# A change to a kernel

A Trainium2 kernel in raw Bass. Each change is traced through the code before it is run; then its result is given, and at the end why.

## The inputs

From the reference program:

~~~python
D_MODEL = 1024
BATCH = 1
SEQ = 512
DEPTH = 1
HEAD_DIM = 64
D_MIX = D_MODEL
N_FOX = (3 * D_MIX // 8) // HEAD_DIM
N_MOBA = (3 * D_MIX // 8) // HEAD_DIM
D_FOX = N_FOX * HEAD_DIM
D_MOBA = N_MOBA * HEAD_DIM
D_LRU = D_MIX - D_FOX - D_MOBA
LRU_GROUP = HEAD_DIM
N_LRU_GROUPS = D_LRU // LRU_GROUP
N_OUT_HEADS = D_MIX // HEAD_DIM
Q_BLOCK = 128
MOBA_BLOCK = 256
MOBA_TOPK = 3
MOBA_Q_CHUNK = 64
CONV_WIDTH = 4
LRU_C = 8.0
D_FF = -(-8 * D_MODEL // (3 * 256)) * 256
ALPHA = (2 * DEPTH) ** 0.25
BETA = (8 * DEPTH) ** -0.25
LN_EPS = 1e-5
RMS_EPS = 1e-6
NEG = -1e30
IN_SIZES = [D_FOX, D_FOX, D_FOX, N_FOX,
            D_MOBA, D_MOBA, D_MOBA,
            D_LRU, D_LRU]
N_IN = sum(IN_SIZES)
IN_SPLITS = [int(s) for s in np.cumsum(IN_SIZES)[:-1]]
kernel_name = "hymba_fox_moba_rglru_deepnorm"
~~~

The reference program's inputs, by name, type and shape:

~~~text
x: float32 [1, 512, 1024]
w_in: float32 [1, 1024, 2822]
b_fgate: float32 [1, 6]
conv_w: float32 [1, 4, 256]
conv_b: float32 [1, 256]
w_rgate: float32 [1, 4, 64, 64]
b_rgate: float32 [1, 256]
w_igate: float32 [1, 4, 64, 64]
b_igate: float32 [1, 256]
lru_lambda: float32 [1, 256]
out_norm_g: float32 [1, 1024]
w_out: float32 [1, 1024, 1024]
ln1_g: float32 [1, 1024]
ln1_b: float32 [1, 1024]
w_ffn_gate: float32 [1, 1024, 2816]
w_ffn_up: float32 [1, 1024, 2816]
w_ffn_down: float32 [1, 2816, 1024]
ln2_g: float32 [1, 1024]
ln2_b: float32 [1, 1024]
~~~

## The kernel

This version passes the check below. Parts that the changes do not touch are left out, as marked.

~~~python
import math
from contextlib import ExitStack
import concourse.bass as bass
from concourse import mybir
def hymba_layer(nc, x, w_in, b_fgate, conv_w, conv_b, w_rgate, b_rgate, w_igate, b_igate, lru_lambda,
                out_norm_g, w_out, ln1_g, ln1_b, w_ffn_gate, w_ffn_up, w_ffn_down, ln2_g, ln2_b, out):
    F32 = mybir.dt.float32
    F32R = mybir.dt.float32r
    ALU = mybir.AluOpType
    ACT = mybir.ActivationFunctionType
    P = 128
    _, S, D = x.shape
    DC = D // P
    ST = S // P
    NFOX = b_fgate.shape[1]
    DH = w_rgate.shape[2]
    DLRU = conv_b.shape[1]
    DFOX = NFOX * DH
    DMOBA = D - DLRU - DFOX
    F = w_ffn_gate.shape[2]
    FT = F // P
    CW = conv_w.shape[1]
    H2 = S
    PAIRS = (DFOX + DMOBA) // P
    FOXP = DFOX // P
    MOBAP = DMOBA // P
    LT = DLRU // P
    YT = D // P
    ALPHA = 2 ** 0.25
    SCALE = 1.0 / math.sqrt(DH)
    BIG = 1e30
    LRU_C = 8.0
    LN_EPS = 1e-5
    RMS_EPS = 1e-6
    BN = 512
    C_FQ, C_FK, C_FV, C_FF = 0, DFOX, 2 * DFOX, 3 * DFOX
    C_MQ = C_FF + NFOX
    C_MK = C_MQ + DMOBA
    C_MV = C_MK + DMOBA
    C_LX = C_MV + DMOBA
    C_LG = C_LX + DLRU
    U_FF = 2 * LT
    U_QKV = U_FF + 1
    U_OUT = U_QKV + 3 * PAIRS
    U_FFN = U_OUT + YT
    U_DOWN = U_FFN + 2 * FT
    SLOTS = 4
# ... lines 48 to 54 left out
    NORMS = YT
# ... lines 56 to 58 left out
    common = ctx.enter_context(ExitStack())
    def sb(stack, name, shape, dt=F32):
        return stack.enter_context(nc.sbuf_tensor(name, shape, dt))
    def sem(name):
        return ctx.enter_context(nc.semaphore(name))
    raw = sb(common, "raw", [P, SLOTS, D])
    w_hi = sb(common, "w_hi", [P, SLOTS, D], F32R)
    w_lo = sb(common, "w_lo", [P, SLOTS, D], F32R)
    a_hi = sb(common, "a_hi", [P, DC, S], F32R)
    a_lo = sb(common, "a_lo", [P, DC, S], F32R)
    x_nat = sb(common, "x_nat", [P, ST, D])
    gb = sb(common, "gb", [P, 2, D])
    ident = sb(common, "ident", [P, P])
    stats = sb(common, "stats", [P, 2, D // BN, 6])
    mv = sb(common, "mv", [P, 2, 2])
    eps = sb(common, "eps", [P, 2])
    rstd_ln = sb(common, "rstd_ln", [P, 2])
    mix = ExitStack()
    q_hi = sb(mix, "q_hi", [P, 2, S], F32R)
    q_lo = sb(mix, "q_lo", [P, 2, S], F32R)
    k_hi = sb(mix, "k_hi", [P, 2, S], F32R)
# ... lines 80 to 109 left out
    PT_STRIDE = S - P
    PT_COLS = (ST - 1) * PT_STRIDE + S
# ... lines 112 to 125 left out
    def fg(k):
        return gb[0:NFOX, k // 2, k % 2 * S:(k % 2 + 1) * S] if k < 4 else yn[0:NFOX, YT + 3 - k, :]
    psum = ctx.enter_context(nc.psum_tensor("psum", [P, 8, H2], F32))
    B_SCORE, B_TRANS, B_OUT = 2, 4, 6
# ... lines 130 to 141 left out
    w_hi_done = sem("w_hi_done")
    w_lo_done = sem("w_lo_done")
    unit_used = sem("unit_used")
# ... lines 145 to 184 left out
    rows_mixed = sem("rows_mixed")
    sum_done = sem("sum_done")
    x1_done = sem("x1_done")
    x1_tr = sem("x1_tr")
    x1_hi_done = sem("x1_hi_done")
    x1_lo_done = sem("x1_lo_done")
# ... lines 191 to 197 left out
    var_done = sem("var_done")
    var_log = sem("var_log")
    rstd_ln_done = sem("rstd_ln_done")
    out_ready = sem("out_ready")
    out_stored = [sem("out_stored0"), sem("out_stored1")]
    rows_down = sem("rows_down")
    dve_step = sem("dve_step")
# ... lines 205 to 208 left out
    out_v = out[0].rearrange("(t p) d -> p t d", p=P)
    def f32(ap):
        return ap.bitcast(F32)
    def unit(u):
        return u % SLOTS
    def score_no(p, i, h):
        return (p * ST + i) * 2 + h + 1
    def by_key(buf, h, i):
        row = buf[:, h, i * P:(i + 1) * P]
        return bass.AP(row.tensor, row.offset, [row.ap[0], [PT_STRIDE, i + 1], [1, P]])
    def blocks(bank, n):
        return psum[:, bank, 0:n * P].rearrange("p (j c) -> p j c", c=P)
    def heads(part):
        return vv[:, :, :, part * DH:(part + 1) * DH]
    def v_blocks():
        return psum[:, B_TRANS, :].rearrange("p (t h c) -> p t h c", t=ST, h=2)
    def wait_y(eng, n):
        if n < LT:
            eng.wait_ge(lru_done, n + 1)
        else:
            eng.wait_ge(half_added, 2 * (n - LT) + 2)
    R_CONV, R_CONVB, R_BR = 0, CW * LT, (CW + 1) * LT
    R_BI, R_LAM, R_G = R_BR + LT, R_BR + 2 * LT, R_BR + 3 * LT
    NPAR = R_G + YT
    PAR_DMAS = 7
    DOWN_TURNS = (FT - 6) // 4
    ATANH = [1.0 / (2 * n + 1) for n in range(1, 9)]
    block = ctx.enter_context(nc.Block())
    @block.sync
    def _(sp):
        def load(u, dst, src):
            if u >= SLOTS:
                sp.wait_ge(w_lo_done, u - SLOTS + 1)
            sp.dma_start(dst, src).then_inc(raw_in[unit(u)], 16)
        def by_chunk(u):
            return raw[:, unit(u), :].rearrange("p (c n) -> p c n", c=DC)
        W = D // ST
        for g in range(ST):
            sp.dma_start(x_nat[:, :, g * W:(g + 1) * W], x_v[:, :, g * W:(g + 1) * W]).then_inc(x_in[g], 16)
            if g == 0:
                load(0, by_chunk(0), w_in_v[:, :, proj_col[0]:proj_col[0] + P])
        for u in range(1, U_OUT):
            load(u, by_chunk(u), w_in_v[:, :, proj_col[u]:proj_col[u] + P])
        sp.wait_ge(fox_ready, 4)
        for i, v in enumerate((ln1_g, ln1_b)):
            sp.dma_start(gb[:, i, :], v[0].partition_broadcast(P)).then_inc(gb_in, 16)
        for n, m in enumerate(out_tiles):
            load(U_OUT + n, raw[:, unit(U_OUT + n), :], w_out[0, m * P:(m + 1) * P, :])
        with sp.Fori(0, FT // 2) as it:
            for k in range(4):
                u = U_FFN + k
                sp.wait_ge(w_lo_done, it * 4 + (u - SLOTS + 1))
                sp.dma_start(by_chunk(u), (gate_v, up_v)[k % 2][:, :, bass.ds(it * (2 * P) + (k // 2) * P, P)])\
                  .then_inc(raw_in[unit(u)], 16)
        for i, v in enumerate((ln2_g, ln2_b)):
            sp.wait_ge(x1_done, ST)
            sp.dma_start(gb[:, i, :], v[0].partition_broadcast(P)).then_inc(gb_in, 16)
        for f in range(FT):
            load(U_DOWN + f, raw[:, unit(U_DOWN + f), :], w_ffn_down[0, f * P:(f + 1) * P, :])
        for s in range(ST):
            sp.wait_ge(out_ready, s + 1)
            sp.dma_start(out_v[:, s, :], z[:, s % 2, :]).then_inc(out_stored[s % 2], 16)
        for b in range(2):
            sp.wait_ge(out_stored[b], 16 * (ST // 2))
    @block.gpsimd
    def _(pool):
        steps = [0]
        def settle(ins):
            steps[0] += 1
            ins.then_inc(pool_step, 1)
            pool.wait_ge(pool_step, steps[0])
        settle(nc.gpsimd.memset(ident[:, :], 0.0))
        nc.gpsimd.affine_select(out=ident[:, :], in_=ident[:, :], compare_op=ALU.not_equal, fill=1.0, base=0,
                                pattern=[[-1, P]], channel_multiplier=1).then_inc(ident_made, 1)
        settle(nc.gpsimd.memset(gate_w[:, :, :], 0.0))
        for g, w in enumerate((w_rgate, w_igate)):
            for t in range(LT):
                for b in range(2):
                    pool.dma_start(gate_w[b * DH:(b + 1) * DH, g * LT + t, b * DH:(b + 1) * DH],
                                   w[0, 2 * t + b, :, :]).then_inc(gate_in, 16)
        nc.gpsimd.memset(xb[:, :, 0:CW - 1], 0.0).then_inc(pad_made, 1)
        settle(nc.gpsimd.memset(eps[:, 0:1], RMS_EPS))
        settle(nc.gpsimd.memset(eps[:, 1:2], LN_EPS))
# ... lines 292 to 308 left out
        def add_times(dst, a, c, b):
            settle(nc.gpsimd.tensor_scalar(fg(0), a, c, None, ALU.add))
            settle(nc.gpsimd.tensor_tensor(dst, fg(0), b, ALU.mult))
        pool.wait_ge(logexp_done, 4)
        pool.wait_ge(ff_read, 1)
        settle(nc.gpsimd.tensor_scalar(fg(3), fg(1), 8.0 / 49, -24.0 / 49, ALU.mult, ALU.add))
        for _ in range(3):
# ... lines 316 to 323 left out
        settle(nc.gpsimd.tensor_scalar(fg(5), fg(5), 2.0, None, ALU.mult))
        nc.gpsimd.tensor_tensor(fg(0), fg(5), fg(2), ALU.add).then_inc(forget_log, 1)
        pool.wait_ge(forget_sum, 1)
        f_hi = f32(fox_k[0:NFOX, :])
        nc.gpsimd.tensor_copy(fox_k[0:NFOX, :], fg(1)).then_inc(fox_ready, 1)
        nc.gpsimd.tensor_copy(fox_g[64:64 + NFOX, :], fg(1)).then_inc(fox_ready, 1)
        pool.wait_ge(fox_ready, 2)
        nc.gpsimd.tensor_tensor(fox_k[32:32 + NFOX, :], fg(1), f_hi, ALU.subtract).then_inc(fox_ready, 1)
        nc.gpsimd.tensor_tensor(fox_g[96:96 + NFOX, :], fg(1), f_hi, ALU.subtract).then_inc(fox_ready, 1)
        pool.wait_ge(fox_ready, 4)
        for p in range(MOBAP, PAIRS):
            pool.wait_ge(scores, score_no(p - 1, ST - 1, 1))
            for h in range(2):
                head = 2 * (p - MOBAP) + h
                nc.gpsimd.tensor_scalar(fox_q[:, h, :], f32(fox_g[:, :]), onehot[:, head:head + 1], None, ALU.mult)\
                  .then_inc(fox_q_done, 1)
    @block.scalar
    def _(act):
        for src, r, n in ((conv_w[0].rearrange("j (t p) -> (j t) p", p=P), R_CONV, CW * LT),
                          (conv_b[0].rearrange("(t p) -> t p", p=P), R_CONVB, LT),
# ... lines 344 to 348 left out
        act.dma_start(bf[:, :], b_fgate[0].rearrange("(h a) -> h a", a=1)).then_inc(par_in, 16)
        def split_w(u, turn=0):
            act.wait_ge(raw_in[unit(u)], turn * 16 + 16 * (u // SLOTS + 1))
            if u >= SLOTS:
                act.wait_ge(unit_used, turn * 4 + (u - SLOTS + 1))
            nc.scalar.activation(w_hi[:, unit(u), :], raw[:, unit(u), :], ACT.Copy).then_inc(w_hi_done, 1)
        for c in range(DC):
            if c == 2:
                split_w(0)
            act.wait_ge(x_tr, c + 1)
            nc.scalar.activation(a_hi[:, c, :], psum[:, 2 + c % 6, :], ACT.Copy).then_inc(x_hi_done, 1)
        split_w(1)
        for t in range(LT):
            split_w(t + 2)
            act.wait_ge(unit_used, t + 1)
            nc.scalar.activation(xb[:, t, CW - 1:], psum[:, t % 2, :], ACT.Copy).then_inc(xb_done, 1)
        for t in range(LT):
            split_w(LT + t + 2)
            act.wait_ge(unit_used, LT + t + 1)
            nc.scalar.activation(lg[:, t, :], psum[:, (LT + t) % 2, :], ACT.Gelu_apprx_tanh).then_inc(gelu_done, 1)
        act.wait_ge(gates_mm, 1)
# ... lines 370 to 390 left out
        def q_high(p, u):
            act.wait_ge(unit_used, u + 1)
            nc.scalar.activation(q_hi[:, p % 2, :], psum[:, u % 2, :], ACT.Copy, scale=-SCALE).then_inc(q_hi_done, 1)
        def k_high(p, u):
            act.wait_ge(unit_used, u + 1)
            nc.scalar.activation(k_hi[:, p % 2, :], psum[:, u % 2, :], ACT.Copy).then_inc(k_hi_done, 1)
        def v_copy(p, u):
            act.wait_ge(unit_used, u + 1)
            if p >= 1:
                act.wait_ge(v_tr, p)
            nc.scalar.activation(vT[:, :], psum[:, u % 2, :], ACT.Copy).then_inc(vT_done, 1)
        def square(n):
            wait_y(act, n)
            if n >= 1:
                act.wait_ge(ms_mm, n)
            nc.scalar.activation(sq[:, :], yraw[:, n % 2, :], ACT.Square).then_inc(sq_done, 1)
# ... lines 407 to 413 left out
        def rstd_rows(n, s):
            k = n * ST + s
            act.wait_ge(var_done, k + 1)
            r = rstd_ln[:, s % 2:s % 2 + 1]
            nc.scalar.activation(r, mv[:, s % 2, 1:2], ACT.Ln, bias=eps[:, 1:2]).then_inc(var_log, 1)
            act.wait_ge(var_log, k + 1)
            nc.scalar.activation(r, r, ACT.Exp, scale=-0.5).then_inc(rstd_ln_done, 1)
        def y_high(n):
            act.wait_ge(yn_done, n + 1)
            act.wait_ge(unit_used, U_OUT)
            nc.scalar.activation(a_hi[:, n, :], yn[:, n, :], ACT.Copy).then_inc(y_hi_done, 1)
        def exponentials(p, i):
            for h in range(2):
                n = score_no(p, i, h)
                act.wait_ge(masked, n)
                if n > 4:
                    act.wait_ge(p_tr, n - 4)
                nc.scalar.activation(prob[:, i % 2, h, 0:(i + 1) * P], smask[:, h, 0:(i + 1) * P], ACT.Exp, scale=-1.0,
                                     bias=nmax[:, h:h + 1], accum_out=rsum[:, h:h + 1]).then_inc(exps, 1)
        def transposed_hi(p, i):
            for h in range(2):
                act.wait_ge(p_tr, score_no(p, i, h))
                if i == 0 and p >= 1:
                    act.wait_ge(pv_done, 2 * (p - 1) + h + 1)
                nc.scalar.activation(by_key(pt_hi, h, i), blocks(B_TRANS + h, i + 1), ACT.Copy).then_inc(pt_hi_done, 1)
        def attend(p, u):
            more = p + 1 < PAIRS
            if not more:
                y_high(0)
            act.wait_ge(v_tr, p + 1)
            if p >= 1:
                act.wait_ge(pv_done, 2 * p)
            nc.scalar.activation(heads(0), v_blocks(), ACT.Copy).then_inc(v_hi_done, 1)
            exponentials(p, 0)
            split_w(u + 2)
            exponentials(p, 1)
            if not more:
                y_high(1)
            transposed_hi(p, 0)
            if p == 0:
                square(0)
                act.wait_ge(consts_made, 1)
                rms(0)
            square(p + 1)
            if more:
                q_high(p + 1, u)
            else:
                y_high(2)
            exponentials(p, 2)
            transposed_hi(p, 1)
            rms(p + 1)
            split_w(u + 3)
            exponentials(p, 3)
            transposed_hi(p, 2)
            if more:
                k_high(p + 1, u + 1)
                split_w(u + 4)
            else:
                y_high(3)
            transposed_hi(p, 3)
            if more:
                v_copy(p + 1, u + 2)
            for h in range(2):
                act.wait_ge(pv_done, 2 * p + h + 1)
                if 2 * p + h >= 1:
                    act.wait_ge(half_added, 2 * p + h)
                nc.scalar.activation(otmp[:, :], psum[DH:P, B_OUT + h, :], ACT.Copy).then_inc(o_copied, 1)
        q_high(0, U_QKV)
        act.wait_ge(root_arg, 1)
# ... lines 483 to 487 left out
        v_copy(0, U_QKV + 2)
        for p in range(PAIRS):
            attend(p, U_QKV + 3 * (p + 1))
        for n in range(LT + 2, NORMS - 1):
            y_high(n)
        square(NORMS - 1)
        rms(NORMS - 1)
        y_high(NORMS - 1)
        for n in range(SLOTS, YT):
            split_w(U_OUT + n)
        def x1_high(s):
            act.wait_ge(x1_tr, s + 1)
            nc.scalar.activation(a_hi[:, :, s * P:(s + 1) * P],
                                 psum[:, 2 * s:2 * s + 2, :].rearrange("p b (c n) -> p (b c) n", n=P),
                                 ACT.Copy).then_inc(x1_hi_done, 1)
        rstd_rows(0, 0)
        for s in range(1, ST - 1):
            rstd_rows(0, s)
            x1_high(s - 1)
        split_w(U_FFN)
        split_w(U_FFN + 1)
        rstd_rows(0, ST - 1)
        x1_high(ST - 2)
        x1_high(ST - 1)
        def ffn_turn(it):
            for f in range(2):
                for k in range(2):
                    split_w(U_FFN + 2 + 2 * f + k, it)
                act.wait_ge(unit_used, it * 4 + (U_FFN + 2 * f + 1))
                if it is not first:
                    act.wait_ge(hid_done, it * 2 + (f - 1))
                nc.scalar.activation(silu[:, f, :], psum[:, 2 * f, :], ACT.Silu).then_inc(silu_done, 1)
        first = 0
        ffn_turn(first)
        with act.Fori(1, FT // 2) as it:
            ffn_turn(it)
        def split_h(f, turn=0):
            if f >= SLOTS:
                act.wait_ge(unit_used, turn * 4 + (U_DOWN + f - SLOTS + 1))
            act.wait_ge(hid_done, turn * 4 + (f + 1))
            nc.scalar.activation(h_hi[:, f % SLOTS, :], hid[:, bass.ds(turn * (4 * S) + f * S, S)], ACT.Copy)\
              .then_inc(h_hi_done, 1)
# ... lines 530 to 541 left out
        nc.scalar.preload_act_table_set("natural_log_exp_and_others")
        for s in range(ST):
            rstd_rows(1, s)
    @block.vector
    def _(dve):
        steps = [0]
        def step(ins):
            steps[0] += 1
            ins.then_inc(dve_step, 1)
        def settled():
            dve.wait_ge(dve_step, steps[0])
        def split_w(u, turn=0):
            dve.wait_ge(w_hi_done, turn * 4 + (u + 1))
            nc.vector.tensor_tensor(w_lo[:, unit(u), :], raw[:, unit(u), :], f32(w_hi[:, unit(u), :]), ALU.subtract)\
              .then_inc(w_lo_done, 1)
        def log_sigmoid(t):
            step(nc.vector.tensor_scalar(t(3), t(1), 2.0, None, ALU.add))
# ... lines 559 to 574 left out
        def q_low(p, u):
            dve.wait_ge(q_hi_done, p + 1)
            nc.vector.scalar_tensor_tensor(q_lo[:, p % 2, :], psum[:, u % 2, :], -SCALE, f32(q_hi[:, p % 2, :]),
                                           ALU.mult, ALU.subtract).then_inc(q_lo_done, 1)
        def k_low(p, u):
            dve.wait_ge(k_hi_done, p + 1)
            nc.vector.tensor_tensor(k_lo[:, p % 2, :], psum[:, u % 2, :], f32(k_hi[:, p % 2, :]), ALU.subtract)\
              .then_inc(k_lo_done, 1)
# ... lines 583 to 596 left out
            def tap(j):
                n = R_CONV + j * LT + t
                return xb[:, t, j:j + S], par[:, n:n + 1]
# ... lines 600 to 642 left out
        def norm(n):
            dve.wait_ge(rstd_done, n + 1)
            g = R_G + y_tile[n]
            nc.vector.scalar_tensor_tensor(yn[:, n, :], yraw[:, n % 2, :], par[:, g:g + 1], rstd[:, :],
                                           ALU.mult, ALU.mult).then_inc(yn_done, 1)
        def y_low(n):
            dve.wait_ge(y_hi_done, n + 1)
            nc.vector.tensor_tensor(a_lo[:, n, :], yn[:, n, :], f32(a_hi[:, n, :]), ALU.subtract).then_inc(y_lo_done, 1)
        def mask_scores(p, i):
            w = (i + 1) * P
            for h in range(2):
                n = score_no(p, i, h)
                dve.wait_ge(scores, n)
                if n > 2:
                    dve.wait_ge(exps, n - 2)
                nc.vector.tensor_tensor_reduce(out=smask[:, h, 0:w], in0=psum[:, B_SCORE + h, 0:w], in1=mask[:, S - w:S],
                                               scale=1.0, scalar=BIG, op0=ALU.add, op1=ALU.min,
                                               accum_out=nmax[:, h:h + 1]).then_inc(masked, 1)
        def normalise(p, i):
            for h in range(2):
                dve.wait_ge(exps, score_no(p, i, h))
                step(nc.vector.reciprocal(rinv[:, h:h + 1], rsum[:, h:h + 1]))
            for h in range(2):
                settled()
                row = prob[:, i % 2, h, 0:(i + 1) * P]
                nc.vector.tensor_scalar(row, row, rinv[:, h:h + 1], None, ALU.mult).then_inc(probs, 1)
        def transposed_lo(p, i):
            for h in range(2):
                dve.wait_ge(pt_hi_done, score_no(p, i, h))
                nc.vector.tensor_tensor(by_key(pt_lo, h, i), blocks(B_TRANS + h, i + 1), f32(by_key(pt_hi, h, i)),
                                        ALU.subtract).then_inc(pt_lo_done, 1)
        def attend(p, u):
            more = p + 1 < PAIRS
            if not more:
                y_low(0)
            mask_scores(p, 0)
            dve.wait_ge(v_hi_done, p + 1)
            nc.vector.tensor_tensor(heads(1), v_blocks(), f32(heads(0)), ALU.subtract).then_inc(v_lo_done, 1)
            normalise(p, 0)
            mask_scores(p, 1)
            split_w(u + 2)
            normalise(p, 1)
            transposed_lo(p, 0)
            if p == 0:
                norm(0)
            if p == MOBAP - 1:
                dve.wait_ge(forget_log, 1)
                nc.vector.tensor_tensor_scan(fg(1), f32(fox_g[0:NFOX, :]), fg(0), 0.0, ALU.mult, ALU.add)\
                  .then_inc(forget_sum, 1)
            if not more:
                y_low(1)
            mask_scores(p, 2)
            if more:
                q_low(p + 1, u)
            else:
                y_low(2)
            transposed_lo(p, 1)
            normalise(p, 2)
            mask_scores(p, 3)
            norm(p + 1)
            split_w(u + 3)
            normalise(p, 3)
            transposed_lo(p, 2)
            if more:
                k_low(p + 1, u + 1)
                split_w(u + 4)
            else:
                y_low(3)
            transposed_lo(p, 3)
            for h in range(2):
                dve.wait_ge(o_copied, 2 * p + h + 1)
                nc.vector.tensor_tensor(yraw[h * DH:(h + 1) * DH, (p + LT) % 2, :], psum[0:DH, B_OUT + h, :],
                                        otmp[:, :], ALU.add).then_inc(half_added, 1)
        split_w(U_QKV + 4)
        dve.wait_ge(consts_made, 1)
        for p in range(PAIRS):
            attend(p, U_QKV + 3 * (p + 1))
        for n in range(LT + 2, NORMS - 1):
            y_low(n)
        norm(NORMS - 1)
        y_low(NORMS - 1)
        for n in range(SLOTS, YT):
            split_w(U_OUT + n)
        def layer_norm(n, s, dst, done):
            zs, m = z[:, s % 2, :], mv[:, s % 2, :]
            step(nc.vector.scalar_tensor_tensor(zs.rearrange("p (b n) -> p b n", b=2), x_nat[:, s, :].rearrange("p (b n) -> p b n", b=2),
                                                ALPHA, psum[:, 2 * s:2 * s + 2, :], ALU.mult, ALU.add))
            settled()
            for b in range(D // BN):
                step(nc.vector.bn_stats(stats[:, s % 2, b, :], zs[:, b * BN:(b + 1) * BN]))
            settled()
            nc.vector.bn_aggr(m, stats[:, s % 2, :, :].rearrange("p b k -> p (b k)")).then_inc(var_done, 1)
            dve.wait_ge(rstd_ln_done, n * ST + s + 1)
            r = rstd_ln[:, s % 2:s % 2 + 1]
            step(nc.vector.tensor_scalar(zs, zs, m[:, 0:1], r, ALU.subtract, ALU.mult))
            settled()
            step(nc.vector.tensor_tensor(zs, zs, gb[:, 0, :], ALU.mult))
            settled()
            nc.vector.tensor_tensor(dst, zs, gb[:, 1, :], ALU.add).then_inc(done, 1)
        def x1_low(s):
            dve.wait_ge(x1_hi_done, s + 1)
            cols = a_hi[:, :, s * P:(s + 1) * P]
            nc.vector.tensor_tensor(a_lo[:, :, s * P:(s + 1) * P],
                                    psum[:, 2 * s:2 * s + 2, :].rearrange("p b (c n) -> p (b c) n", n=P),
                                    f32(cols), ALU.subtract).then_inc(x1_lo_done, 1)
        dve.wait_ge(gb_in, 32)
        for s in range(ST):
            if s < ST - 1:
                dve.wait_ge(rows_mixed, s + 1)
            else:
                dve.wait_ge(unit_used, U_FFN)
            layer_norm(0, s, x_nat[:, s, :], x1_done)
            if s >= 1:
                x1_low(s - 1)
            if s == ST - 2:
                split_w(U_FFN)
                split_w(U_FFN + 1)
        x1_low(ST - 1)
        def ffn_turn(it):
            for f in range(2):
                for k in range(2):
                    split_w(U_FFN + 2 + 2 * f + k, it)
                dve.wait_ge(silu_done, it * 2 + (f + 1))
                dve.wait_ge(unit_used, it * 4 + (U_FFN + 2 * f + 2))
                nc.vector.tensor_tensor(hid[:, bass.ds(it * (2 * S) + f * S, S)], psum[:, 2 * f + 1, :], silu[:, f, :],
                                        ALU.mult).then_inc(hid_done, 1)
        ffn_turn(0)
        with dve.Fori(1, FT // 2) as it:
            ffn_turn(it)
        def split_h(f, turn=0):
            dve.wait_ge(h_hi_done, turn * 4 + (f + 1))
            nc.vector.tensor_tensor(h_lo[:, f % SLOTS, :], hid[:, bass.ds(turn * (4 * S) + f * S, S)],
                                    f32(h_hi[:, f % SLOTS, :]), ALU.subtract).then_inc(h_lo_done, 1)
        split_h(0)
        split_h(1)
# ... lines 778 to 786 left out
            split_h(f)
        dve.wait_ge(gb_in, 64)
        for s in range(ST):
            dve.wait_ge(rows_down, s + 1)
            if s >= 2:
                dve.wait_ge(out_stored[s % 2], 16 * (s // 2))
            layer_norm(1, s, z[:, s % 2, :], out_ready)
    @block.tensor
    def _(pe):
        def three(dst, s_hi, s_lo, m_hi, m_lo, start, stop):
            nc.tensor.matmul(dst, s_hi, m_hi, start=start, stop=False)
            nc.tensor.matmul(dst, s_hi, m_lo, start=False, stop=False)
            return nc.tensor.matmul(dst, s_lo, m_hi, start=False, stop=stop)
        def unit_ready(u, turn=0):
            pe.wait_ge(w_lo_done, turn * 4 + (u + 1))
        def chunk(dst, u, c):
            cols = slice(c * P, (c + 1) * P)
            return three(dst, w_hi[:, unit(u), cols], w_lo[:, unit(u), cols], a_hi[:, c, :], a_lo[:, c, :],
                         c == 0, c == DC - 1)
        def bank_free(u):
            v = u - 2
            if 0 <= v < LT:
                pe.wait_ge(xb_done, v + 1)
            elif LT <= v < 2 * LT:
                pe.wait_ge(gelu_done, v - LT + 1)
            elif v == U_FF:
                pe.wait_ge(ff_read, 1)
            elif v > U_FF:
                p, k = divmod(v - U_QKV, 3)
                pe.wait_ge((q_lo_done, k_lo_done, vT_done)[k], p + 1)
        def project(u, quarter):
# ... lines 818 to 824 left out
            if quarter == 3:
                last.then_inc(unit_used, 1)
        def gates():
            pe.wait_ge(conv_done, LT)
            pe.wait_ge(gate_in, 16 * 4 * LT)
            for g in range(2):
                for t in range(LT):
                    last = nc.tensor.matmul(psum[:, 2 + g * LT + t, :], gate_w[:, g * LT + t, :], xc[:, t, :],
                                            start=True, stop=True)
            last.then_inc(gates_mm, 1)
        def mean_square(n):
            pe.wait_ge(sq_done, n + 1)
            if n >= 1:
                pe.wait_ge(ms_read, n)
            nc.tensor.matmul(psum[:, B_OUT, :], blockmean[:, :], sq[:, :], start=True, stop=True).then_inc(ms_mm, 1)
        def transpose_v(p):
            pe.wait_ge(vT_done, p + 1)
            if p >= 1:
                pe.wait_ge(pt_lo_done, score_no(p - 1, ST - 1, 0))
            for t in range(ST):
                last = nc.tensor.transpose(psum[:, B_TRANS, t * P:(t + 1) * P], vT[:, t * P:(t + 1) * P], ident[:, :])
            last.then_inc(v_tr, 1)
        def score(p, i):
            w = (i + 1) * P
            if i == 0:
                pe.wait_ge(q_lo_done, p + 1)
                pe.wait_ge(k_lo_done, p + 1)
            for h in range(2):
                n = score_no(p, i, h)
                if n > 2:
                    pe.wait_ge(masked, n - 2)
                dst = psum[:, B_SCORE + h, 0:w]
                rows = slice(h * DH, (h + 1) * DH)
                cols = slice(i * P, (i + 1) * P)
                fox = p >= MOBAP
                if fox:
                    pe.wait_ge(fox_q_done, 2 * (p - MOBAP) + h + 1)
                    nc.tensor.matmul(dst, fox_q[:, h, cols], fox_k[:, 0:w], start=True, stop=False)
                b = p % 2
                three(dst, q_hi[rows, b, cols], q_lo[rows, b, cols], k_hi[rows, b, 0:w], k_lo[rows, b, 0:w],
                      not fox, True).then_inc(scores, 1)
        def transpose_p(p, i):
            for h in range(2):
                n = score_no(p, i, h)
                pe.wait_ge(probs, n)
                if n > 2:
                    pe.wait_ge(pt_lo_done, n - 2)
                if i == 0 and h == 0:
                    pe.wait_ge(v_lo_done, p + 1)
                for j in range(i + 1):
                    last = nc.tensor.transpose(psum[:, B_TRANS + h, j * P:(j + 1) * P],
                                               prob[:, i % 2, h, j * P:(j + 1) * P], ident[:, :])
                last.then_inc(p_tr, 1)
        def values(p, h):
            pe.wait_ge(pt_lo_done, score_no(p, ST - 1, h))
# ... lines 880 to 882 left out
            for j in range(ST):
                cols = slice(j * PT_STRIDE + j * P, j * PT_STRIDE + S)
                for buf in (pt_hi, pt_lo):
                    last = nc.tensor.matmul(psum[:, B_OUT + h, j * P:S], vv[:, j, h, :], buf[:, h, cols],
                                            start=(j == 0 and buf is pt_hi), stop=(j == ST - 1 and buf is pt_lo))
            last.then_inc(pv_done, 1)
        def rows_times(s, a_parts, w_slot, first, last_one, only=None):
            hi, lo = (a[:, s * P:(s + 1) * P] for a in a_parts)
            steps = [(hi, w_hi, 0), (hi, w_hi, 1), (hi, w_lo, 0), (hi, w_lo, 1), (lo, w_hi, 0), (lo, w_hi, 1)]
            for k in (only if only is not None else range(6)):
                a, w, half = steps[k]
                last = nc.tensor.matmul(psum[:, 2 * s + half, :], a, w[:, w_slot, half * S:(half + 1) * S],
                                        start=first and k < 2, stop=last_one and k >= 4)
            return last
        def mix_rows(s, n, only=None):
            if s == 0 or n >= SLOTS:
                unit_ready(U_OUT + n)
                pe.wait_ge(y_lo_done, n + 1)
            return rows_times(s, (a_hi[:, n, :], a_lo[:, n, :]), unit(U_OUT + n), n == 0, n == YT - 1, only)
        def attend(p, beside):
            take = iter(beside)
            def piece(n=1):
                for _ in range(n):
                    next(take)()
            piece()
            transpose_v(p)
            score(p, 0)
            piece()
            score(p, 1)
            piece()
            transpose_p(p, 0)
            piece()
            if p == 0:
                mean_square(0)
            score(p, 2)
            piece()
            transpose_p(p, 1)
            mean_square(p + 1)
            piece()
            score(p, 3)
            transpose_p(p, 2)
            piece(3)
            transpose_p(p, 3)
            piece()
            values(p, 0)
            piece()
            values(p, 1)
            piece()
        pe.wait_ge(ident_made, 1)
        for c in range(DC):
            pe.wait_ge(x_in[c * ST // DC], 16)
            if c >= 6:
                pe.wait_ge(x_lo_done, c - 5)
            for t in range(ST):
                last = nc.tensor.transpose(psum[:, 2 + c % 6, t * P:(t + 1) * P], x_nat[:, t, c * P:(c + 1) * P],
                                           ident[:, :])
            last.then_inc(x_tr, 1)
        for u in range(U_FF):
            for quarter in range(4):
                project(u, quarter)
            if u == 0:
                pe.wait_ge(par_in, 16 * PAR_DMAS)
                pe.wait_ge(x_lo_done, DC)
                nc.tensor.transpose(psum[:, 7, 0:NPAR], par_rows[0:NPAR, :], ident[0:NPAR, 0:NPAR]).then_inc(par_tr, 1)
            if u == U_FF - 2:
# ... lines 948 to 952 left out
        for p in range(PAIRS):
# ... lines 954 to 958 left out
            attend(p, beside)
        pe.wait_ge(masked, score_no(PAIRS - 1, ST - 1, 1))
        for n in range(SLOTS):
            mix_rows(1, n)
        mean_square(NORMS - 1)
        pe.wait_ge(pt_lo_done, score_no(PAIRS - 1, ST - 1, 1))
        for n in range(SLOTS):
            mix_rows(2, n)
        pe.wait_ge(ms_read, NORMS)
        for n in range(SLOTS):
            mix_rows(3, n).then_inc(unit_used, 1)
        def transpose_x1(s):
            pe.wait_ge(x1_done, s + 1)
            for c in range(DC):
                last = nc.tensor.transpose(psum[:, 2 * s + c // 4, (c % 4) * P:(c % 4 + 1) * P],
                                           x_nat[:, s, c * P:(c + 1) * P], ident[:, :])
            last.then_inc(x1_tr, 1)
        for s in range(ST):
            for n in range(SLOTS, YT):
                last = mix_rows(s, n)
                if s == ST - 1:
                    last.then_inc(unit_used, 1)
            if s < ST - 1:
                last.then_inc(rows_mixed, 1)
            if s >= 1:
                transpose_x1(s - 1)
        transpose_x1(ST - 1)
        pe.wait_ge(x1_lo_done, ST)
        def ffn_turn(it):
            for k in range(4):
                unit_ready(U_FFN + k, it)
                if it is not first:
                    pe.wait_ge((silu_done, hid_done)[k % 2], it * 2 + (k // 2 - 1))
                for c in range(DC):
                    last = chunk(psum[:, k, :], U_FFN + k, c)
                last.then_inc(unit_used, 1)
        first = 0
        ffn_turn(first)
        with pe.Fori(1, FT // 2) as it:
            ffn_turn(it)
        pe.wait_ge(silu_done, FT)
        pe.wait_ge(hid_done, FT)
        def down(f, s, turn=0):
            return rows_times(s, (h_hi[:, f % SLOTS, :], h_lo[:, f % SLOTS, :]), unit(U_DOWN + f),
                              f == 0, f == FT - 1)
        def down_ready(f, turn=0):
            unit_ready(U_DOWN + f, turn)
            pe.wait_ge(h_lo_done, turn * 4 + (f + 1))
        for f in range(2):
            down_ready(f)
            for s in range(ST):
                last = down(f, s)
            last.then_inc(unit_used, 1)
        with pe.Fori(0, DOWN_TURNS) as it:
            for f in range(2, 6):
                down_ready(f, it)
                for s in range(ST):
                    last = down(f, s)
                last.then_inc(unit_used, 1)
        for s in range(ST):
            for f in range(FT - 4, FT):
                if s == 0:
                    down_ready(f)
                last = down(f, s)
            last.then_inc(rows_down, 1)
    ctx.close()
_INS = ['x', 'w_in', 'b_fgate', 'conv_w', 'conv_b', 'w_rgate', 'b_rgate', 'w_igate', 'b_igate', 'lru_lambda',
        'out_norm_g', 'w_out', 'ln1_g', 'ln1_b', 'w_ffn_gate', 'w_ffn_up', 'w_ffn_down', 'ln2_g', 'ln2_b']
def kernel(**inputs):
# ... lines 1028 to 1032 left out
    for name in _INS:
        a = np.ascontiguousarray(inputs[name])
        arrays[f"in_{name}_dram"] = a
        args.append(nc.dram_tensor(f"in_{name}_dram", a.shape, mybir.dt.from_np(a.dtype), kind="ExternalInput").ap())
    shape = np.shape(inputs['x'])
    args.append(nc.dram_tensor("out_0_dram", shape, mybir.dt.float32, kind="ExternalOutput").ap())
# ... lines 1039 to 1042 left out
~~~

## The check

Each version is built for the chip and then run in the instruction-level simulator with its race detector on. The run must end, and the outputs must be finite and agree with the reference within bounds. A version can fail by a data race, a semaphore race, a deadlock, NaN or inf, wrong values, a read of memory that it has not written, or a refusal by the build. The simulator fills memory that was never written with NaN and refuses most reads of bytes that still belong to an earlier tile. The race detector takes semaphore waits and drains, with what follows from them, as order. Queue order serves between TensorE's matmuls and transposes, except in the row-tile case below; on another engine it does not order a compute instruction's write after an earlier compute instruction's read, whatever the distance. It also counts as data races, when nothing orders them, two engines on one PSUM bank and 32-partition quadrant, reads included; two matmuls from different row tiles of one tiling mode into one bank and quadrant; and two Pool instructions in which different Q7 cores both read or both write the same 16 partitions, the cores being counted from each operand's start partition. A wait on an engine's compute instruction covers its earlier compute instructions. Most reads of SBUF or PSUM bytes last written under another tensor's name are refused, padding included.

## Change 1, to the kernel above

~~~diff
--- before.py
+++ after.py
@@ -73,6 +73,7 @@
     mv = sb(common, "mv", [P, 2, 2])
     eps = sb(common, "eps", [P, 2])
     rstd_ln = sb(common, "rstd_ln", [P, 2])
+    root_t = sb(common, "root_t", [P, 2, 4])
     mix = ExitStack()
     q_hi = sb(mix, "q_hi", [P, 2, S], F32R)
     q_lo = sb(mix, "q_lo", [P, 2, S], F32R)
@@ -218,6 +219,8 @@
         return bass.AP(row.tensor, row.offset, [row.ap[0], [PT_STRIDE, i + 1], [1, P]])
     def blocks(bank, n):
         return psum[:, bank, 0:n * P].rearrange("p (j c) -> p j c", c=P)
+    def x1_blocks(s, b):
+        return psum[:, 2 * s + b, :].rearrange("p (c n) -> p c n", n=P)
     def heads(part):
         return vv[:, :, :, part * DH:(part + 1) * DH]
     def v_blocks():
@@ -261,15 +264,17 @@
                 sp.dma_start(by_chunk(u), (gate_v, up_v)[k % 2][:, :, bass.ds(it * (2 * P) + (k // 2) * P, P)])\
                   .then_inc(raw_in[unit(u)], 16)
         for i, v in enumerate((ln2_g, ln2_b)):
-            sp.wait_ge(x1_done, ST)
+            sp.wait_ge(x1_done, 2 * ST)
             sp.dma_start(gb[:, i, :], v[0].partition_broadcast(P)).then_inc(gb_in, 16)
         for f in range(FT):
             load(U_DOWN + f, raw[:, unit(U_DOWN + f), :], w_ffn_down[0, f * P:(f + 1) * P, :])
         for s in range(ST):
-            sp.wait_ge(out_ready, s + 1)
-            sp.dma_start(out_v[:, s, :], z[:, s % 2, :]).then_inc(out_stored[s % 2], 16)
+            for b in range(2 if s < ST - 1 else 1):
+                cols = slice(b * BN, (b + 1) * BN)
+                sp.wait_ge(out_ready, 2 * s + b + 1)
+                sp.dma_start(out_v[:, s, cols], z[:, s % 2, cols]).then_inc(out_stored[s % 2], 16)
         for b in range(2):
-            sp.wait_ge(out_stored[b], 16 * (ST // 2))
+            sp.wait_ge(out_stored[b], 32 * (ST // 2))
     @block.gpsimd
     def _(pool):
         steps = [0]
@@ -337,6 +342,10 @@
                 head = 2 * (p - MOBAP) + h
                 nc.gpsimd.tensor_scalar(fox_q[:, h, :], f32(fox_g[:, :]), onehot[:, head:head + 1], None, ALU.mult)\
                   .then_inc(fox_q_done, 1)
+        for u in range(U_FFN, U_FFN + 2):
+            pool.wait_ge(w_hi_done, u + 1)
+            nc.gpsimd.tensor_tensor(w_lo[:, unit(u), :], raw[:, unit(u), :], f32(w_hi[:, unit(u), :]), ALU.subtract)\
+              .then_inc(w_lo_done, 1)
     @block.scalar
     def _(act):
         for src, r, n in ((conv_w[0].rearrange("j (t p) -> (j t) p", p=P), R_CONV, CW * LT),
@@ -445,10 +454,12 @@
                 act.wait_ge(pv_done, 2 * p)
             nc.scalar.activation(heads(0), v_blocks(), ACT.Copy).then_inc(v_hi_done, 1)
             exponentials(p, 0)
+            if p >= 1:
+                values_out(p - 1)
             split_w(u + 2)
-            exponentials(p, 1)
             if not more:
                 y_high(1)
+            exponentials(p, 1)
             transposed_hi(p, 0)
             if p == 0:
                 square(0)
@@ -473,6 +484,7 @@
             transposed_hi(p, 3)
             if more:
                 v_copy(p + 1, u + 2)
+        def values_out(p):
             for h in range(2):
                 act.wait_ge(pv_done, 2 * p + h + 1)
                 if 2 * p + h >= 1:
@@ -488,6 +500,7 @@
         v_copy(0, U_QKV + 2)
         for p in range(PAIRS):
             attend(p, U_QKV + 3 * (p + 1))
+        values_out(PAIRS - 1)
         for n in range(LT + 2, NORMS - 1):
             y_high(n)
         square(NORMS - 1)
@@ -496,18 +509,18 @@
         for n in range(SLOTS, YT):
             split_w(U_OUT + n)
         def x1_high(s):
-            act.wait_ge(x1_tr, s + 1)
-            nc.scalar.activation(a_hi[:, :, s * P:(s + 1) * P],
-                                 psum[:, 2 * s:2 * s + 2, :].rearrange("p b (c n) -> p (b c) n", n=P),
-                                 ACT.Copy).then_inc(x1_hi_done, 1)
+            for b in range(2):
+                act.wait_ge(x1_tr, 2 * s + b + 1)
+                nc.scalar.activation(a_hi[:, 4 * b:4 * b + 4, s * P:(s + 1) * P], x1_blocks(s, b), ACT.Copy)\
+                  .then_inc(x1_hi_done, 1)
         rstd_rows(0, 0)
         for s in range(1, ST - 1):
             rstd_rows(0, s)
             x1_high(s - 1)
         split_w(U_FFN)
         split_w(U_FFN + 1)
+        x1_high(ST - 2)
         rstd_rows(0, ST - 1)
-        x1_high(ST - 2)
         x1_high(ST - 1)
         def ffn_turn(it):
             for f in range(2):
@@ -542,14 +555,17 @@
         nc.scalar.preload_act_table_set("natural_log_exp_and_others")
         for s in range(ST):
             rstd_rows(1, s)
+        act.wait_ge(out_ready, 2 * ST)
+        act.dma_start(out_v[:, ST - 1, BN:], z[:, (ST - 1) % 2, BN:]).then_inc(out_stored[(ST - 1) % 2], 16)
     @block.vector
     def _(dve):
         steps = [0]
         def step(ins):
             steps[0] += 1
             ins.then_inc(dve_step, 1)
-        def settled():
-            dve.wait_ge(dve_step, steps[0])
+            return steps[0]
+        def settled(n=None):
+            dve.wait_ge(dve_step, n or steps[0])
         def split_w(u, turn=0):
             dve.wait_ge(w_hi_done, turn * 4 + (u + 1))
             nc.vector.tensor_tensor(w_lo[:, unit(u), :], raw[:, unit(u), :], f32(w_hi[:, unit(u), :]), ALU.subtract)\
@@ -680,17 +696,22 @@
             nc.vector.tensor_tensor(heads(1), v_blocks(), f32(heads(0)), ALU.subtract).then_inc(v_lo_done, 1)
             normalise(p, 0)
             mask_scores(p, 1)
-            split_w(u + 2)
+            if p >= 1:
+                values_sum(p - 1)
+            if not more:
+                y_low(1)
+            else:
+                split_w(u + 2)
             normalise(p, 1)
             transposed_lo(p, 0)
+            if not more:
+                split_w(u + 2)
             if p == 0:
                 norm(0)
             if p == MOBAP - 1:
                 dve.wait_ge(forget_log, 1)
                 nc.vector.tensor_tensor_scan(fg(1), f32(fox_g[0:NFOX, :]), fg(0), 0.0, ALU.mult, ALU.add)\
                   .then_inc(forget_sum, 1)
-            if not more:
-                y_low(1)
             mask_scores(p, 2)
             if more:
                 q_low(p + 1, u)
@@ -699,16 +720,21 @@
             transposed_lo(p, 1)
             normalise(p, 2)
             mask_scores(p, 3)
-            norm(p + 1)
-            split_w(u + 3)
+            if more:
+                norm(p + 1)
+                split_w(u + 3)
             normalise(p, 3)
             transposed_lo(p, 2)
+            if not more:
+                split_w(u + 3)
+                norm(p + 1)
             if more:
                 k_low(p + 1, u + 1)
                 split_w(u + 4)
             else:
                 y_low(3)
             transposed_lo(p, 3)
+        def values_sum(p):
             for h in range(2):
                 dve.wait_ge(o_copied, 2 * p + h + 1)
                 nc.vector.tensor_tensor(yraw[h * DH:(h + 1) * DH, (p + LT) % 2, :], psum[0:DH, B_OUT + h, :],
@@ -717,47 +743,57 @@
         dve.wait_ge(consts_made, 1)
         for p in range(PAIRS):
             attend(p, U_QKV + 3 * (p + 1))
+        values_sum(PAIRS - 1)
         for n in range(LT + 2, NORMS - 1):
             y_low(n)
         norm(NORMS - 1)
         y_low(NORMS - 1)
         for n in range(SLOTS, YT):
             split_w(U_OUT + n)
-        def layer_norm(n, s, dst, done):
-            zs, m = z[:, s % 2, :], mv[:, s % 2, :]
-            step(nc.vector.scalar_tensor_tensor(zs.rearrange("p (b n) -> p b n", b=2), x_nat[:, s, :].rearrange("p (b n) -> p b n", b=2),
-                                                ALPHA, psum[:, 2 * s:2 * s + 2, :], ALU.mult, ALU.add))
-            settled()
-            for b in range(D // BN):
-                step(nc.vector.bn_stats(stats[:, s % 2, b, :], zs[:, b * BN:(b + 1) * BN]))
+        def layer_norm(n, s, dst, summed, done, between=None):
+            k = n * ST + s
+            m = mv[:, s % 2, :]
+            var, root, t = m[:, 1:2], rstd_ln[:, s % 2:s % 2 + 1], root_t[:, s % 2, :]
+            half = [slice(b * BN, (b + 1) * BN) for b in range(2)]
+            zs = [z[:, s % 2, half[b]] for b in range(2)]
+            for b in range(2):
+                dve.wait_ge(summed, 2 * s + b + 1)
+                settled(step(nc.vector.scalar_tensor_tensor(zs[b], x_nat[:, s, half[b]], ALPHA, psum[:, 2 * s + b, :],
+                                                            ALU.mult, ALU.add)))
+                step(nc.vector.bn_stats(stats[:, s % 2, b, :], zs[b]))
             settled()
             nc.vector.bn_aggr(m, stats[:, s % 2, :, :].rearrange("p b k -> p (b k)")).then_inc(var_done, 1)
-            dve.wait_ge(rstd_ln_done, n * ST + s + 1)
-            r = rstd_ln[:, s % 2:s % 2 + 1]
-            step(nc.vector.tensor_scalar(zs, zs, m[:, 0:1], r, ALU.subtract, ALU.mult))
-            settled()
-            step(nc.vector.tensor_tensor(zs, zs, gb[:, 0, :], ALU.mult))
-            settled()
-            nc.vector.tensor_tensor(dst, zs, gb[:, 1, :], ALU.add).then_inc(done, 1)
+            dve.wait_ge(var_done, k + 1)
+            shifted = step(nc.vector.tensor_scalar(t[:, 0:1], var, LN_EPS, None, ALU.add))
+            scaled = [step(nc.vector.scalar_tensor_tensor(zs[0], zs[0], m[:, 0:1], gb[:, 0, half[0]],
+                                                          ALU.subtract, ALU.mult))]
+            dve.wait_ge(rstd_ln_done, k + 1)
+            settled(shifted)
+            a = step(nc.vector.scalar_tensor_tensor(t[:, 1:2], t[:, 0:1], root, root, ALU.mult, ALU.mult))
+            if between and s == ST - 1:
+                between()
+            scaled.append(step(nc.vector.scalar_tensor_tensor(zs[1], zs[1], m[:, 0:1], gb[:, 0, half[1]],
+                                                              ALU.subtract, ALU.mult)))
+            settled(a)
+            settled(step(nc.vector.tensor_scalar(t[:, 2:3], t[:, 1:2], -0.5, 1.5, ALU.mult, ALU.add)))
+            settled(step(nc.vector.tensor_tensor(t[:, 3:4], t[:, 2:3], root, ALU.mult)))
+            for b in range(2):
+                settled(scaled[b])
+                nc.vector.scalar_tensor_tensor(dst[:, half[b]], zs[b], t[:, 3:4], gb[:, 1, half[b]],
+                                               ALU.mult, ALU.add).then_inc(done, 1)
+            if between and s < ST - 1:
+                between()
         def x1_low(s):
-            dve.wait_ge(x1_hi_done, s + 1)
-            cols = a_hi[:, :, s * P:(s + 1) * P]
-            nc.vector.tensor_tensor(a_lo[:, :, s * P:(s + 1) * P],
-                                    psum[:, 2 * s:2 * s + 2, :].rearrange("p b (c n) -> p (b c) n", n=P),
-                                    f32(cols), ALU.subtract).then_inc(x1_lo_done, 1)
+            for b in range(2):
+                dve.wait_ge(x1_hi_done, 2 * s + b + 1)
+                cols = slice(s * P, (s + 1) * P)
+                nc.vector.tensor_tensor(a_lo[:, 4 * b:4 * b + 4, cols], x1_blocks(s, b),
+                                        f32(a_hi[:, 4 * b:4 * b + 4, cols]), ALU.subtract).then_inc(x1_lo_done, 1)
         dve.wait_ge(gb_in, 32)
         for s in range(ST):
-            if s < ST - 1:
-                dve.wait_ge(rows_mixed, s + 1)
-            else:
-                dve.wait_ge(unit_used, U_FFN)
-            layer_norm(0, s, x_nat[:, s, :], x1_done)
-            if s >= 1:
-                x1_low(s - 1)
-            if s == ST - 2:
-                split_w(U_FFN)
-                split_w(U_FFN + 1)
+            layer_norm(0, s, x_nat[:, s, :], rows_mixed, x1_done, (lambda: x1_low(s - 1)) if s >= 1 else None)
         x1_low(ST - 1)
+        dve.wait_ge(w_lo_done, U_FFN + 2)
         def ffn_turn(it):
             for f in range(2):
                 for k in range(2):
@@ -787,10 +823,9 @@
             split_h(f)
         dve.wait_ge(gb_in, 64)
         for s in range(ST):
-            dve.wait_ge(rows_down, s + 1)
             if s >= 2:
-                dve.wait_ge(out_stored[s % 2], 16 * (s // 2))
-            layer_norm(1, s, z[:, s % 2, :], out_ready)
+                dve.wait_ge(out_stored[s % 2], 32 * (s // 2))
+            layer_norm(1, s, z[:, s % 2, :], rows_down, out_ready)
     @block.tensor
     def _(pe):
         def three(dst, s_hi, s_lo, m_hi, m_lo, start, stop):
@@ -799,9 +834,9 @@
             return nc.tensor.matmul(dst, s_lo, m_hi, start=False, stop=stop)
         def unit_ready(u, turn=0):
             pe.wait_ge(w_lo_done, turn * 4 + (u + 1))
-        def chunk(dst, u, c):
+        def chunk(dst, u, c, rows=slice(0, S)):
             cols = slice(c * P, (c + 1) * P)
-            return three(dst, w_hi[:, unit(u), cols], w_lo[:, unit(u), cols], a_hi[:, c, :], a_lo[:, c, :],
+            return three(dst, w_hi[:, unit(u), cols], w_lo[:, unit(u), cols], a_hi[:, c, rows], a_lo[:, c, rows],
                          c == 0, c == DC - 1)
         def bank_free(u):
             v = u - 2
@@ -894,6 +929,7 @@
                 last = nc.tensor.matmul(psum[:, 2 * s + half, :], a, w[:, w_slot, half * S:(half + 1) * S],
                                         start=first and k < 2, stop=last_one and k >= 4)
             return last
+        HALF = [(0, 2, 4), (1, 3, 5)]
         def mix_rows(s, n, only=None):
             if s == 0 or n >= SLOTS:
                 unit_ready(U_OUT + n)
@@ -904,10 +940,15 @@
             def piece(n=1):
                 for _ in range(n):
                     next(take)()
-            piece()
-            transpose_v(p)
-            score(p, 0)
-            piece()
+            if p + 1 < PAIRS:
+                piece()
+                transpose_v(p)
+                score(p, 0)
+                piece()
+            else:
+                transpose_v(p)
+                score(p, 0)
+                piece(2)
             score(p, 1)
             piece()
             transpose_p(p, 0)
@@ -968,24 +1009,37 @@
         for n in range(SLOTS):
             mix_rows(3, n).then_inc(unit_used, 1)
         def transpose_x1(s):
-            pe.wait_ge(x1_done, s + 1)
             for c in range(DC):
+                if c % 4 == 0:
+                    pe.wait_ge(x1_done, 2 * s + c // 4 + 1)
                 last = nc.tensor.transpose(psum[:, 2 * s + c // 4, (c % 4) * P:(c % 4 + 1) * P],
                                            x_nat[:, s, c * P:(c + 1) * P], ident[:, :])
-            last.then_inc(x1_tr, 1)
+                if c % 4 == 3:
+                    last.then_inc(x1_tr, 1)
+                elif c == 0 and s == ST - 2:
+                    last.then_inc(unit_used, 1)
         for s in range(ST):
-            for n in range(SLOTS, YT):
-                last = mix_rows(s, n)
-                if s == ST - 1:
-                    last.then_inc(unit_used, 1)
-            if s < ST - 1:
+            for b in range(2):
+                for n in range(SLOTS, YT):
+                    last = mix_rows(s, n, HALF[b])
+                    if s == ST - 1 and b == 1 and n < YT - 1:
+                        last.then_inc(unit_used, 1)
                 last.then_inc(rows_mixed, 1)
             if s >= 1:
                 transpose_x1(s - 1)
-        transpose_x1(ST - 1)
-        pe.wait_ge(x1_lo_done, ST)
-        def ffn_turn(it):
-            for k in range(4):
+        for rows in range(2):
+            for k in range(2):
+                pe.wait_ge(x1_lo_done, 4 * (rows + 1))
+                unit_ready(U_FFN + k)
+                for c in range(DC):
+                    last = chunk(psum[:, k, rows * (S // 2):(rows + 1) * (S // 2)], U_FFN + k, c,
+                                 slice(rows * (S // 2), (rows + 1) * (S // 2)))
+                if rows == 1:
+                    last.then_inc(unit_used, 1)
+            if rows == 0:
+                transpose_x1(ST - 1)
+        def ffn_turn(it, units=range(4)):
+            for k in units:
                 unit_ready(U_FFN + k, it)
                 if it is not first:
                     pe.wait_ge((silu_done, hid_done)[k % 2], it * 2 + (k // 2 - 1))
@@ -993,14 +1047,14 @@
                     last = chunk(psum[:, k, :], U_FFN + k, c)
                 last.then_inc(unit_used, 1)
         first = 0
-        ffn_turn(first)
+        ffn_turn(first, range(2, 4))
         with pe.Fori(1, FT // 2) as it:
             ffn_turn(it)
         pe.wait_ge(silu_done, FT)
         pe.wait_ge(hid_done, FT)
-        def down(f, s, turn=0):
+        def down(f, s, only=None):
             return rows_times(s, (h_hi[:, f % SLOTS, :], h_lo[:, f % SLOTS, :]), unit(U_DOWN + f),
-                              f == 0, f == FT - 1)
+                              f == 0, f == FT - 1, only)
         def down_ready(f, turn=0):
             unit_ready(U_DOWN + f, turn)
             pe.wait_ge(h_lo_done, turn * 4 + (f + 1))
@@ -1016,11 +1070,12 @@
                     last = down(f, s)
                 last.then_inc(unit_used, 1)
         for s in range(ST):
-            for f in range(FT - 4, FT):
-                if s == 0:
-                    down_ready(f)
-                last = down(f, s)
-            last.then_inc(rows_down, 1)
+            for b in range(2):
+                for f in range(FT - 4, FT):
+                    if s == 0 and b == 0:
+                        down_ready(f)
+                    last = down(f, s, HALF[b])
+                last.then_inc(rows_down, 1)
     ctx.close()
 _INS = ['x', 'w_in', 'b_fgate', 'conv_w', 'conv_b', 'w_rgate', 'b_rgate', 'w_igate', 'b_igate', 'lru_lambda',
         'out_norm_g', 'w_out', 'ln1_g', 'ln1_b', 'w_ffn_gate', 'w_ffn_up', 'w_ffn_down', 'ln2_g', 'ln2_b']
~~~

### Trace

**Step 1. The hunks in order.**
- `root_t` [P,2,4] is added to `common`, 32 bytes per partition. `x1_blocks(s, b)` views bank 2s+b.
- SP: the `x1_done` target becomes 8. Output is stored by halves, `out_ready` counts to 8 and `out_stored` to 64.
- Pool: computes `w_lo` for U_FFN and U_FFN+1 and increments `w_lo_done`.
- ACT: `values_out(p-1)` moves into the next `attend`; `y_high(1)` moves; `x1_high` goes by halves; `x1_high(2)` precedes `rstd_rows(0, 3)`; ACT issues the last output DMA.
- DVE: `values_sum` is deferred; `y_low(1)`, `split_w` and `norm` move in the last pair; `layer_norm` is rewritten with a refinement of rstd; `x1_low` goes by halves.
- PE: the last pair's pieces move; `mix_rows`, `transpose_x1` and `down` go by halves; units U_FFN and U_FFN+1 run in two column halves.

Sizes: LT=2, PAIRS=6, MOBAP=3, ST=4, YT=8, NORMS=8, U_FFN=U_OUT+8. The unseen lines (parts of kernel, log_sigmoid, project, rms, values) are not guessed at.

**Step 2. Deferred value sums.** Can bank 6 or 7 be overwritten before its later reader? In `attend(p)`, p≥1, `mean_square(p + 1)` waits `sq_done` p+2, and `square(p+1)` waits through `wait_y` for `half_added` 2(p+1-2)+2 = 2p. That count includes both halves of pair p-1. `values(p, h)` follows on the same PE queue, so both banks are safe. ACT reads `psum[DH:P]` and DVE reads `psum[0:DH]` after `o_copied`; these are different quadrants anyway.

Does `yraw` collide? `values_sum(p-1)` writes y number p+1 in slot (p+1)%2, last holding y number p-1. `norm(p-1)` was issued in `attend(p-2)`, or in `attend(0)` for number 0; later `settled()` waits cover it, and its `rstd_done` wait follows the square. At the tail, number 7 replaces number 5, normalised in `attend(4)`.

**Step 3. A cycle in the attention order?** For p=1, ACT runs exponentials(1,0), then `values_out(0)`; h=1 waits `half_added` 1. DVE gives that after `mask_scores(1,1)`, which needs PE's score(1,1) and exponentials(1,0). Neither needs `values_out`, and `pv_done` 2 came in `attend(0)`. The same holds at p=3. At p=5, PE does `transpose_v`, `score(5,0)`, two pieces. The printed calls still take 12 pieces; which piece each one is lies in left-out lines, though `mix_rows` waits show what any of them can need. `y_low(0)` is DVE's first item, `y_low(1)` precedes `normalise(5,1)`, and `split_w(u+2)` follows `transposed_lo(5,0)`, while ACT produced the matching `w_hi` earlier. `split_w(u+3)` and `norm(6)` wait for `transpose_p(2)` and `mean_square(6)`, both issued before `piece(3)`. `y_low(3)` then needs only `norm(3)`'s product. No cycle appears among the printed waits.

**Step 4. Two engines on `w_lo_done`.** Can Pool increment before DVE has finished U_FFN-1? Pool waits `w_hi_done` U_FFN+1. ACT's `split_w(U_FFN)` waits `unit_used` U_OUT+5, given by `mix_rows(3, 4, HALF[1])`. PE had already passed `unit_ready(U_OUT+7)` at s=0, which needs `w_lo_done` U_FFN. So all DVE increments precede Pool's. DVE's next ones come after `dve.wait_ge(w_lo_done, U_FFN + 2)`. The count is unambiguous throughout.

Is the slot free? The same `unit_used` increment follows every read of U_OUT+4's `w_hi` and `w_lo`; U_OUT+6 serves the next. SP refills `raw` only at `w_lo_done` U_FFN+1 and U_FFN+2, after Pool's reads. Both Pool operations start at partition 0, so each core stays in its own 16 partitions, and SBUF operands are legal there.

**Step 5. `unit_used` total.** Four from `mix_rows(3,n)`, n=0..3; three from n=4,5,6 in half 1; the eighth from `transpose_x1(2)` at c=0, after n=7 on the queue. That makes U_FFN. Two more arrive in the rows==1 pass and two in `ffn_turn(first, range(2, 4))`, giving U_FFN+4 as the loop expects.

**Step 6. First layer norm, machine order.** `rows_mixed` reaches 8; half b names bank 2s+b, and PE moves to another bank before DVE reads it. At s=1 `between` is `x1_low(0)`, after both `x1_done` increments; PE transposes x1(0) after mixing s=1, so ACT gets `x1_tr` 1 and 2. At s=3 DVE waits `rstd_ln_done` 4 only after increasing `var_done` to 4. ACT first does both weight splits, then `x1_high(2)`, needing `x1_tr` 6, which needs `x1_done` 6 from s=2. Then `rstd_rows(0,3)` runs; DVE proceeds into `x1_low(2)` with `x1_hi_done` 6 available. PE's rows=0 pass waits `x1_lo_done` 4, available at s=2's end, then `transpose_x1(3)`. The chain terminates.

**Step 7. Inside `layer_norm`.** Is an in-place write unordered after a read? `scaled` overwrites zs after `wait_ge(var_done, k + 1)`, which covers `bn_aggr` and the earlier `bn_stats`. `t[:, 0:1]` is settled by `shifted`, t1 by `a`, t2 and t3 by their own steps, and both scaled halves are covered by the final ones. `root_t` columns are each written before being read. ACT's next Ln in an `rstd_ln` slot waits a `var_done` two tiles later, behind DVE's readers.
Values: t1=(var+eps)r², t2=1.5-0.5t1, t3=r·t2, one Newton step. The result (z-mean)·gamma·t3+beta is correct.

**Step 8. Split first FFN units.** rows=0 reads a_hi/a_lo columns 0:256, tiles 0 and 1, while ACT and DVE write columns 256 on. Banks 0 and 1 were last read by `x1_low(0)`, covered by `x1_lo_done` 4. The rows=1 start clears bank bits, not data, as the Trainium skill says of PSUM; the first group is already finished, so its columns survive. Banks 6 and 7 are transposed into after `x1_done` 7 and 8, behind their DVE reads.

**Step 9. Output.** Slot 0 has four DMAs, 64; slot 1 has three from SP and one from ACT, 64. For s=2 and s=3 DVE waits 32, and only the earlier tile's two DMAs can have run, so partial completions cannot fool it. ACT waits `out_ready` 8. `down` halves give `rows_down` 1..8, with f=0..3 of the tail made ready at s=0, b=0. The `gb` reload waits `x1_done` 8, after the last read.

**Step 10. Weighing.** No printed fault was found. The riskiest new access is Pool's `w_lo` write and shared increment; `act.wait_ge(unit_used, turn * 4 + (u - SLOTS + 1))` closes it, with `dve.wait_ge(w_lo_done, U_FFN + 2)` on the far side. The left-out waits in `values` are the remaining doubt. The forecast is a pass.

Verdict before the run: it passes the check (chance of passing: 87 in 100).

### Result

The version passed the check.

## Why change 1 passed

A near version failed with a data race:

~~~text
RaceCondition: Single-core race (core 0)
READ(root_t) without proper synchronization with prior op WRITE(root_t) which is DVE instruction #368, but this READ is only synchronized with DVE instructions through #367.
Prior Instruction I-1854 : DVE TensorScalarPtr wait:S[var_done]>=1 out=[dt.float32@root_t_set:[[8, 128], [1, 1]]] in=[dt.float32@mv_set+1:[[4, 128], [1, 1]], 0.00001] op0=AluOpType.add reverse0=False op1=AluOpType.bypass reverse1=False apply_transpose=False is_tensor_scalar_addr=False is_scalar_tensor_tensor=False is_tensor_tensor_scan=False negate_second_output=False  update:S[dve_step]++1
[cut]
~~~

From that version to this one (the hunks that bear on the fault; 9 others are left out):

~~~diff
--- before.py
+++ after.py
@@ -750,8 +765,9 @@
             nc.vector.bn_aggr(m, stats[:, s % 2, :, :].rearrange("p b k -> p (b k)")).then_inc(var_done, 1)
             dve.wait_ge(var_done, k + 1)
-            step(nc.vector.tensor_scalar(t[:, 0:1], var, LN_EPS, None, ALU.add))
+            shifted = step(nc.vector.tensor_scalar(t[:, 0:1], var, LN_EPS, None, ALU.add))
             scaled = [step(nc.vector.scalar_tensor_tensor(zs[0], zs[0], m[:, 0:1], gb[:, 0, half[0]],
                                                           ALU.subtract, ALU.mult))]
             dve.wait_ge(rstd_ln_done, k + 1)
+            settled(shifted)
             a = step(nc.vector.scalar_tensor_tensor(t[:, 1:2], t[:, 0:1], root, root, ALU.mult, ALU.mult))
             if between and s == ST - 1:
~~~

The version holds because each Vector-engine write is waited on before a later Vector instruction reads it. The easiest place to break is `t[:, 0:1]` in `layer_norm`.

In the near version, `step(nc.vector.tensor_scalar(t[:, 0:1], var, LN_EPS, None, ALU.add))` is followed by `dve.wait_ge(rstd_ln_done, k + 1)` and the read that makes `t[:, 1:2]`. That wait reaches back through ScalarE only to `bn_aggr`, whose `var_done` ScalarE awaited. The addition comes after `bn_aggr`.

The message agrees: the write of `root_t` is instruction #368 (I-1854, waiting `S[var_done]>=1`), and the read is synchronized only through #367, likely `bn_aggr`.

The passing version keeps the step number in `shifted` and adds `settled(shifted)` before the read, a `dve_step` wait that covers the write.

The deciding rule is in the skill pages and the message alike. The VectorE page says that the drain does not make a same-engine read after a write safe without a semaphore, though it measured one intervening op as enough to remove the stale read. The checker still refused the near version, which has such an op between; there the two differ in strictness.

On a chip. No chip run of this version is shown, and a pass in the simulator leaves that open.

The trace in hindsight. The forecast was right. Step 7 decided it: "`t[:, 0:1]` is settled by `shifted`" names the line that the near version lacks, though step 10 ranked Pool's `w_lo` write as riskiest.

Step 3 is false in "`y_low(3)` then needs only `norm(3)`'s product": it waits `y_hi_done` 4, which ScalarE gives in `y_high(3)`, queued after `exponentials(5, 3)` and `transposed_hi(5, 2)`. Those need `mask_scores(5, 3)` and `normalise(5, 2)`, both earlier on VectorE, so no cycle follows.

The counts in steps 4, 5, 6 and 9 recount correctly. The pieces in step 3 and the `values` waits rested on left-out lines; the pass settles both doubts for the simulator.

To carry over. When a reciprocal root is refined with small Vector-engine steps around a ScalarE handshake, check that each intermediate is covered by a wait or an explicit drain before it is read: of the Vector-engine work, a wait on the other engine covers only what that engine's own waits had covered, not Vector instructions issued afterwards.
